# A change to a kernel

A Trainium2 kernel in Tile. Each change is traced through the code before it is run; then its result is given, and at the end why.

## The inputs

From the reference program:

~~~python
D_MODEL = 1024
BATCH = 1
SEQ = 256
DEPTH = 2
N_MIXERS = 2
HEAD_SIZE = 64
N_HEADS = D_MODEL // HEAD_SIZE
DECAY_LORA = 64
ICLR_LORA = 64
GATE_LORA = 160
GN_EPS = 64e-5
LRU_WIDTH = D_MODEL
LRU_BLOCK = 256
LRU_BLOCKS = LRU_WIDTH // LRU_BLOCK
CONV_WIDTH = 4
LRU_C = 8.0
D_FF = 7 * D_MODEL // 2
N_EXPERTS = 8
TOP_K = 2
NORM_EPS = 1e-6
N_RWKV = (DEPTH + 1) // 2
N_LRU = DEPTH // 2
N_DENSE = (DEPTH + 1) // 2
N_MOE = DEPTH // 2
kernel_name = 'hybrid_rwkv7_rglru_moe_adaln'
_drawn_inputs = setup_inputs
def setup_inputs(seed: int = 0) -> dict:
    key = jax.random.key(seed)
    counter = [0]
    def nxt():
        counter[0] += 1
        return jax.random.fold_in(key, counter[0])
    def nrm(shape, scale):
        return jax.random.normal(nxt(), shape, jnp.float32) * scale
    def unif(shape, lo, hi):
        return jax.random.uniform(nxt(), shape, jnp.float32, lo, hi)
    D, F, E, W = D_MODEL, D_FF, N_EXPERTS, LRU_WIDTH
    NR, NL, ND, NM = N_RWKV, N_LRU, N_DENSE, N_MOE
    u = unif((NL, W), 0.9, 0.999)
    a_base = u ** (1.0 / LRU_C)
    lam = jnp.log(a_base) - jnp.log1p(-a_base)
    return {
        'x': nrm((BATCH, SEQ, D), 1.0),
        'c': nrm((BATCH, D), 1.0),
        'ada_w': nrm((DEPTH, D, 6 * D), 0.1 * D ** -0.5),
        'ada_b': nrm((DEPTH, 6 * D), 0.01),
        'norm_g': 1.0 + nrm((DEPTH, 2, D), 0.05),
        'final_g': 1.0 + nrm((D,), 0.05),
        'rwkv_mu': unif((NR, 6, D), 0.0, 1.0),
        'rwkv_w_rkv': nrm((NR, 3, D, D), D ** -0.5),
        'rwkv_w_o': nrm((NR, D, D), D ** -0.5),
        'rwkv_w0': unif((NR, D), -6.0, -1.0),
        'rwkv_w1': nrm((NR, D, DECAY_LORA), 0.1 * D ** -0.5),
        'rwkv_w2': nrm((NR, DECAY_LORA, D), 0.1 * DECAY_LORA ** -0.5),
        'rwkv_a0': nrm((NR, D), 0.1),
        'rwkv_a1': nrm((NR, D, ICLR_LORA), D ** -0.5),
        'rwkv_a2': nrm((NR, ICLR_LORA, D), 0.1 * ICLR_LORA ** -0.5),
        'rwkv_g1': nrm((NR, D, GATE_LORA), D ** -0.5),
        'rwkv_g2': nrm((NR, GATE_LORA, D), GATE_LORA ** -0.5),
        'rwkv_k_k': 0.85 + nrm((NR, D), 0.05),
        'rwkv_k_a': 1.0 + nrm((NR, D), 0.05),
        'rwkv_r_k': nrm((NR, N_HEADS, HEAD_SIZE), 0.1),
        'rwkv_gn_w': 1.0 + nrm((NR, D), 0.05),
        'rwkv_gn_b': nrm((NR, D), 0.01),
        'lru_w_in': nrm((NL, D, 2 * W), D ** -0.5),
        'lru_conv_w': nrm((NL, CONV_WIDTH, W), CONV_WIDTH ** -0.5),
        'lru_conv_b': nrm((NL, W), 0.01),
        'lru_w_gates': nrm((NL, LRU_BLOCKS, LRU_BLOCK, 2 * LRU_BLOCK), LRU_BLOCK ** -0.5),
        'lru_b_gates': nrm((NL, LRU_BLOCKS, 2 * LRU_BLOCK), 0.01),
        'lru_lam': lam,
        'lru_w_out': nrm((NL, W, D), W ** -0.5),
        'ffn_w_gu': nrm((ND, D, 2 * F), D ** -0.5),
        'ffn_w_d': nrm((ND, F, D), F ** -0.5),
        'moe_w_router': nrm((NM, D, E), D ** -0.5),
        'moe_b_router': nrm((NM, E), 0.01),
        'moe_w_gu': nrm((NM, E, D, 2 * F), D ** -0.5),
        'moe_w_d': nrm((NM, E, F, D), F ** -0.5),
    }
def setup_inputs(seed=0):
    import zlib
    import numpy as np
    out = dict(_drawn_inputs(seed))
    spreads = {}
    factors = {'rwkv_w1': 8.0,
     'rwkv_w2': 8.0,
     'rwkv_gn_b': 2.911,
     'lru_b_gates': 24.279,
     'moe_b_router': 3.216}
    for name, (base, spread) in spreads.items():
        noise = np.random.default_rng([zlib.crc32(name.encode()), seed]).standard_normal(out[name].shape)
        drawn = base * np.exp(spread * noise) if base else spread * noise
        out[name] = __import__('jax').numpy.asarray(drawn.astype(out[name].dtype))
    for name, factor in factors.items():
        out[name] = (out[name] * factor).astype(out[name].dtype)
    return out
~~~

## The kernel

This version passes the check below. Parts that the changes do not touch are left out, as marked.

~~~python
import math
from contextlib import ExitStack
import concourse.bass as bass
import concourse.tile as tile
from concourse import mybir
F32 = mybir.dt.float32
F32R = mybir.dt.float32r
BF16 = mybir.dt.bfloat16
I32 = mybir.dt.int32
AF = mybir.ActivationFunctionType
ALU = mybir.AluOpType
AX = mybir.AxisListType
PSUM = bass.MemoryType.PSUM
P = 128
D = 1024
T = 256
KT = D // P
H = 16
# ... lines 19 to 22 left out
CAP = 128
KAPPA = math.exp(-0.5)
# ... lines 25 to 30 left out
VC = {n: 8 * i for i, n in enumerate(_VECS)}
# ... lines 32 to 43 left out
class Stream:
# ... lines 45 to 51 left out
    def add(self, ap, ncols, hook=None, whole=False, cut=False):
        o = 0
        while o < ncols:
            w = min(self.rcols, ncols - o)
            if hook is not None or whole:
                self.items.append(("hook" if hook else "whole", ap, o, w, hook))
            else:
                for q in range(0, w, self.pcols):
                    self.items.append(("cut" if cut else "piece", ap, o, w, q))
            o += w
# ... lines 62 to 66 left out
    def grow(self, pool, at=0):
# ... lines 68 to 79 left out
    def _emit(self, k):
        nc = self.nc
        kind, ap, o, w, x = self.items[k]
        if kind in ("hook", "whole"):
            rt = self.raw()
# ... lines 85 to 105 left out
    def next(self):
        while True:
            k = self.used
            self.used += 1
            seen = sum(1 for t in self.items[k + 1:self.emitted] if t[0] != "hook")
            while self.emitted < len(self.items) and (self.emitted <= k or seen < self.ahead):
                if self.emitted > k and self.items[self.emitted][0] != "hook":
                    seen += 1
                self._emit(self.emitted)
                self.emitted += 1
            r = self.out.pop(k)
            if r is not None:
                return r
class RawQueue:
    def __init__(self, nc, pool, bufs):
        self.nc, self.pool, self.bufs = nc, pool, bufs
        self.items, self.tiles, self.used = [], [], 0
    def add(self, ap):
        self.items.append(ap)
# ... lines 125 to 130 left out
    def next(self):
        self.load(self.used + self.bufs)
        self.used += 1
        return self.tiles[self.used - 1]
def overflow(tc, io, raw, mod, hh, hl, posm, msk, cmb, xt, gt2, iota, ident):
    nc = tc.nc
    V, S, TE = nc.vector, nc.scalar, nc.tensor
    with ExitStack() as ox:
        op = ox.enter_context(tc.tile_pool(name="ovf", bufs=1))
        pg = ox.enter_context(tc.tile_pool(name="psOv", bufs=1, space=PSUM))
# ... lines 141 to 200 left out
def kernel_body(tc, io, out, dbg=None):
    nc = tc.nc
    dbg = dbg or {}
    V, S, G, TE = nc.vector, nc.scalar, nc.gpsimd, nc.tensor
    def mm(o, l, r, start, stop):
        TE.matmul(o, l, r, start=start, stop=stop)
# ... lines 207 to 210 left out
    def dump(name, ap):
        if name in dbg:
            nc.sync.dma_start(dbg[name], ap)
    ctx = ExitStack()
    with ctx:
# ... lines 216 to 218 left out
        def vc(n, j):
            return vec[:, VC[n] + j:VC[n] + j + 1]
        ident = vec[:, VC["ident"]:VC["ident"] + P]
        cst = cp.tile([P, NCST], F32, name="cst")
        def cc(n, w):
            return cst[:, CC[n]:CC[n] + w]
        mask, tri, iota, smask = cc("mask", 256).rearrange("p (j t) -> p j t", j=2), cc("tri", 128), cc("iota", 128), cc("smask", 256)
        lt8 = cc("lt8", 64).rearrange("p (a b) -> p a b", a=8)
        ind = cc("ind", 256).rearrange("p (c h) -> p c h", c=8)
# ... lines 228 to 240 left out
        condr = cp.tile([P, D], F32, name="condr")
        mods = cp.tile([P, 12, 8], F32, name="mods")
        def mod(l, seg, ct=None):
            m = l * 6 + seg
            return mods[:, m, :] if ct is None else mods[:, m, ct:ct + 1]
        def ada_cols(rt, l, seg, c0, n, behind=None):
            dst = mod(l, seg)
            for z in range(n):
                src = rt[:, z * D:(z + 1) * D]
                ins = V.scalar_tensor_tensor(src, src, 1.0, condr, ALU.mult, ALU.mult, accum_out=dst[:, c0 + z:c0 + z + 1])
                if behind is not None:
                    order(tc, ins, behind[1])
            cs = slice(c0, c0 + n)
            col = lambda nm: vec[:, VC[nm] + c0:VC[nm] + c0 + n]
            V.scalar_tensor_tensor(dst[:, cs], dst[:, cs], 0.0 if seg in (0, 3) else 1.0, col(f"b{l}{seg}"), ALU.add, ALU.add)
            if seg in (1, 4):
                V.tensor_tensor(dst[:, cs], dst[:, cs], col(f"ng{l}{seg // 4}"), ALU.mult)
        def ada(st, l, seg):
            st.add(io["ada"][l, seg], KT * D, lambda rt, o, w: ada_cols(rt, l, seg, o // D, w // D, st.behind))
        def rows(cols, dst, pool, psp, ptag, nm, dtag="diag", dbufs=1, pbufs=None):
            for half in range(2):
                dg = pool.tile([P, 512], F32, tag=dtag, name=f"dg{nm}{half}", bufs=dbufs)
                V.tensor_tensor(dg.rearrange("p (a b) -> p a b", a=4), ident[:, None, :].broadcast_to([P, 4, P]),
                                cols[:, half * 4:half * 4 + 4, None].broadcast_to([P, 4, P]), ALU.mult)
                ps = psp.tile([P, 512], F32, tag=ptag, name=f"rw{nm}{half}", bufs=pbufs)
                mm(ps, ones, dg, True, True)
                S.copy(dst[:, half * 512:(half + 1) * 512], ps)
        def rstd(pool, src, junk, nm):
            ss = pool.tile([P, 1], F32, tag="ssq", name="ssq" + nm)
            S.activation(junk, src, AF.Square, accum_out=ss)
            S.activation(ss, ss, AF.Sqrt, bias=eps_n, scale=1.0 / D)
            V.reciprocal(ss, ss)
            return ss
        def rstd_halves(ssh):
            rs = ssh[:, 0:1]
            V.tensor_tensor(rs, rs, ssh[:, 1:2], ALU.add)
            S.activation(rs, rs, AF.Sqrt, bias=eps_n, scale=1.0 / D)
# ... lines 278 to 281 left out
        def add_half(pool, nm, i, n, ps, gtr, ssh, bufs=None):
            sl = slice(n * 512, (n + 1) * 512)
            tmp = pool.tile([P, 512], F32, tag="rtmp", name=f"rt{nm}{n}{i}", bufs=bufs)
            a = V.tensor_tensor(tmp, ps, gtr[:, sl], ALU.mult)
            V.tensor_tensor(xt[:, i, sl], xt[:, i, sl], tmp, ALU.add)
            return a, S.activation(tmp, xt[:, i, sl], AF.Square, accum_out=ssh[:, n:n + 1])
        def norm_t(pool, psp, ptag, nm, i, ssh):
            xn = pool.tile([P, D], F32, tag="xn", name=f"xn{nm}{i}")
            rs = rstd_halves(ssh)
            S.activation(xn[:, 0:512], xt[:, i, 0:512], AF.Copy, scale=rs)
            V.tensor_scalar(xn[:, 512:D], xt[:, i, 512:D], rs, None, ALU.mult)
            pss = []
            for c2 in range(2):
                ps = psp[c2].tile([P, 4, P], F32, tag=ptag[c2], name=f"ntp{nm}{i}{c2}")
                for q in range(4):
                    ct = c2 * 4 + q
                    TE.transpose(ps[:, q, :], xn[:, ct * P:(ct + 1) * P], ident)
                pss.append(ps)
            return pss
        def norm_m(pool, nm, i, pss, xh, xl, l, seg):
            tk = slice(i * P, (i + 1) * P)
            for c2, ps in enumerate(pss):
                h = [pool.tile([P, 2, P], F32, tag=f"hsp{z}", name=f"hsp{nm}{i}{c2}{z}", bufs=2) for z in range(2)]
                for z in range(2):
                    ct = c2 * 4 + 2 * z
                    V.tensor_scalar(h[0][:, z, :], ps[:, 2 * z, :], mod(l, seg + 1, ct), mod(l, seg, ct), ALU.mult, ALU.add)
                    S.activation(h[1][:, z, :], ps[:, 2 * z + 1, :], AF.Identity, bias=mod(l, seg, ct + 1),
                                 scale=mod(l, seg + 1, ct + 1))
                for z in range(2):
                    cs = slice(c2 * 4 + z, c2 * 4 + 4, 2)
                    a = S.copy(xh[:, cs, tk], h[z])
                    b = V.tensor_tensor(xl[:, cs, tk], h[z], xh[:, cs, tk].bitcast(F32), ALU.subtract)
            return a, b
        xpool = ctx.enter_context(tc.tile_pool(name="xp", bufs=1, side="right"))
        hp = ctx.enter_context(tc.tile_pool(name="xhl", bufs=1, side="right"))
        xt = xpool.tile([P, 2, D], F32, name="xt")
        wkr = ExitStack()
        raw = wkr.enter_context(tc.tile_pool(name="rawA", bufs=4, side="right"))
        psx = ExitStack()
# ... lines 321 to 326 stand in the diff
        pk = rk.enter_context(tc.tile_pool(name="wkk", bufs=2, side="right"))
        r3 = ExitStack()
        p3 = r3.enter_context(tc.tile_pool(name="wk3", bufs=1, side="right"))
        r4 = ExitStack()
        p4 = r4.enter_context(tc.tile_pool(name="wk4", bufs=1, side="right"))
        wk = ExitStack()
        pl = wk.enter_context(tc.tile_pool(name="wkl", bufs=1))
        q = RawQueue(nc, raw, 4)
        for z in range(4):
            q.add(io["ada"][0, 1, :, z * 2048:(z + 1) * 2048])
            q.add(io["ada"][0, 0, :, z * 2048:(z + 1) * 2048])
# ... lines 338 to 353 stand in the diff
            rt = q.next()
            ada_cols(rt, 0, seg, 2 * z, 2)
        nc.sync.dma_start(vec, io["vec"])
        nc.sync.dma_start(condr, io["c"].broadcast_to([P, D]))
        q.load(1)
        nc.sync.dma_start(xt, x_src)
        q.load(2)
        S.activation(condr, condr, AF.Silu)
        hT = p3.tile([P, KT, T + 1], F32, name="hT")
        xx = pmv.tile([P, KT, T], F32, name="xx")
        V.memset(hT[:, :, 0:1], 0.0)
        Lw = p4.tile([P, KT, 288], F32, name="Lw")
        nc.sync.dma_start(Lw, io["lora1"].rearrange("p (k n) -> p k n", k=KT))
        q.load(4)
        indT = p2.tile([32, KT, P], F32, name="indT", bufs=1)
        wa2 = pk.tile([P, D], F32, name="wa2", bufs=1)
        Lm = p4.tile([P, KT, 288], F32, name="Lm")
        for j, o, w in ((3, 0, 64), (4, 64, 64), (5, 128, 160)):
            m = VC[f"mu{j}"]
            G.tensor_tensor(Lm[:, :, o:o + w], Lw[:, :, o:o + w], vec[:, m:m + 8, None].broadcast_to([P, KT, w]), ALU.mult)
        hid = pk.tile([P, 2, T], F32, name="hid", bufs=1)
        G.memset(hid, 0.0)
        s2 = cp.tile([P, 8], F32, name="s2")
# ... lines 377 to 381 left out
        S.activation(z1, z1, AF.Exp, scale=-1.0)
# ... lines 383 to 394 left out
        bgh = vec[:, VC["bg"]:VC["bg"] + 16]
        V.tensor_scalar(bgh, bgh, 0.5, None, ALU.mult)
        xnT = []
        xn0 = [p4.tile([P, D], F32, name=f"xn0{i}") for i in range(2)]
        for i in range(2):
            rs = rstd(p4, xt[:, i, :], xn0[i], f"n0{i}")
            S.activation(xn0[i], xt[:, i, :], AF.Copy, scale=rs)
        for c2 in range(4):
            ps = pa.tile([P, 2, T], F32, tag=("kr", "y")[c2 % 2], name=f"ntp0{c2}")
            for z in range(2):
                ct = 2 * c2 + z
                for i in range(2):
                    TE.transpose(ps[:, z, i * P:(i + 1) * P], xn0[i][:, ct * P:(ct + 1) * P], ident)
            xnT.append(ps)
        kh = hp.tile([P, KT, T], F32R, tag="xh", name="kh")
        kl = hp.tile([P, KT, T], F32R, tag="xl", name="kl")
        def mixf(dst, j, ct):
            V.scalar_tensor_tensor(dst, xx[:, ct, :], vc(f"mu{j}", ct), hT[:, ct, 1:], ALU.mult, ALU.add)
        def mixsplit(j, nm, xh, xl, ct):
            tmp = pk.tile([P, T], F32, tag="mtmp", name=f"mt{nm}{ct}")
            mixf(tmp, j, ct)
            S.copy(xh[:, ct, :], tmp)
            V.tensor_tensor(xl[:, ct, :], tmp, xh[:, ct, :].bitcast(F32), ALU.subtract)
        lp = [pa.tile([P, 288], F32, tag="big", name=f"lp{i}") for i in range(2)]
        for z in range(4):
            ada_step(1, z)
            ada_step(0, z)
# ... lines 422 to 424 left out
            if z == 2:
                nc.sync.dma_start(indT, io["indT"].rearrange("h (c p) -> h c p", c=KT))
            for y in range(2):
                ct = 2 * z + y
                S.activation(hT[:, ct, 1:], xnT[z][:, y, :], AF.Identity, bias=mod(0, 0, ct), scale=mod(0, 1, ct))
                V.tensor_tensor(xx[:, ct, :], hT[:, ct, :T], hT[:, ct, 1:], ALU.subtract)
                mixsplit(1, "k", kh, kl, ct)
                for i in range(2):
                    mm(lp[i], hT[:, ct, 1 + i * P:1 + (i + 1) * P], Lw[:, ct, :], ct == 0, False)
                for i in range(2):
                    mm(lp[i], xx[:, ct, i * P:(i + 1) * P], Lm[:, ct, :], False, ct == KT - 1)
        dump("hT", hT)
        hs = [p4.tile([P, 288], F32, name=f"hs{i}") for i in range(2)]
        sg1 = pl.tile([P, T], F32, name="sg1")
        sg2 = pl.tile([32, T], F32, name="sg2")
        psw = pa.tile([P, T], F32, tag="tp", name="psw", bufs=1)
        psg = pa.tile([P, 2, T], F32, tag="ss", name="psg", bufs=1)
        for i in range(2):
            tk = slice(i * P, (i + 1) * P)
            S.copy(hs[i], lp[i])
            TE.transpose(psw[:, tk], hs[i][:, 0:P], ident)
            TE.transpose(psg[:, 0, tk], hs[i][:, P:2 * P], ident)
            TE.transpose(psg[0:32, 1, tk], hs[i][:, 2 * P:288], ident)
        S.activation(hid[0:64, 0, :], psw[0:64, :], AF.Tanh)
        S.copy(hid[64:128, 1, :], psw[64:128, :])
        S.activation(sg1, psg[:, 0, :], AF.Tanh, scale=0.5)
        S.activation(sg2, psg[0:32, 1, :], AF.Tanh, scale=0.5)
        V.tensor_scalar(sg1, sg1, 0.5, 0.5, ALU.mult, ALU.add)
        V.tensor_scalar(sg2, sg2, 0.5, 0.5, ALU.mult, ALU.add)
        hw0 = p2.tile([P, 4, 8], F32, name="hw0", bufs=1)
        V.tensor_scalar(hw0[:, 0, :], vec[:, VC["w0"]:VC["w0"] + 8], 0.5, None, ALU.mult)
        V.tensor_scalar(hw0[:, 1, :], vec[:, VC["a0"]:VC["a0"] + 8], 0.5, None, ALU.mult)
# ... lines 457 to 463 stand in the diff
        AR = pma.tile([P, KT, 2, 4, 64], F32, name="AR")
# ... lines 465 to 473 stand in the diff
        for c2 in range(4):
            ps = pa.tile([P, 2, T], F32, tag="kr", name=f"psk{c2}")
            rt = q.next()
            for z in range(2):
                ct = 2 * c2 + z
                wh = pk.tile([P, D], F32R, tag="wh", name=f"wkh{ct}")
                wl = pk.tile([P, D], F32R, tag="wl", name=f"wkl{ct}")
                src = rt[:, z * D:(z + 1) * D]
                S.copy(wh, src)
                V.tensor_tensor(wl, src, wh.bitcast(F32), ALU.subtract)
# ... lines 484 to 503 stand in the diff
        scl = pma.tile([P, KT, 4], F32, name="scl")
        for i in range(2):
            V.tensor_copy(scl[:, :, 2 * i:2 * i + 2], AR[:, :, i, 0:4:3, 63])
        rn = p2.tile([32, T], F32, name="rn", bufs=1)
# ... lines 508 to 514 stand in the diff
        BKt = pm.tile([P, KT, 4, 128], F32, name="BKt")
        MT = pm.tile([P, H, 4, 128], F32, name="MT")
# ... lines 517 to 607 stand in the diff
                rt = q.next()
                for kk in range(4):
# ... lines 610 to 619 stand in the diff
            ur = slice(64, 128) if par == 0 else slice(0, 64)
            for g in range(2):
# ... lines 622 to 652 stand in the diff
                V.tensor_copy(Xf[u0:u0 + 32, nh * 16:(nh + 1) * 16, 32:64], px[u0:u0 + 32])
        sv.close()
        mvx.close()
        yx = ExitStack()
        py_ = yx.enter_context(tc.tile_pool(name="yT", bufs=1, side="right"))
        yT = [py_.tile([P, KT, P], F32, name=f"yT{i}") for i in range(2)]
        ch = ExitStack()
        pc = ch.enter_context(tc.tile_pool(name="chp", bufs=2, side="right"))
        Sb = [[pc.tile([P, 4, 2, 64], F32, name=f"Sb{g}{z}", bufs=1) for z in range(2)] for g in range(2)]
        for g in range(2):
# ... lines 663 to 673 stand in the diff
            G.tensor_tensor(gv[:, i, :], gv[:, i, :], gn[:, 0:D], ALU.mult)
        Sc = [None, None]
        ys = {}
        def y_mm(c):
            par = c % 2
            tr = slice(64 * par, 64 * par + 64)
            for g in range(2):
# ... lines 681 to 687 stand in the diff
                else:
                    V.tensor_tensor(d, d, ps[tr], ALU.add)
        yn = {}
        def gnorm(i):
            b8 = lambda a: a[:, :, None].broadcast_to([P, 8, 64])
            for g in range(2):
                yc = ys[i, g]
                mu = pc.tile([P, 8], F32, tag="gmu", name=f"gmu{i}{g}")
                va = pc.tile([P, 8], F32, tag="gva", name=f"gva{i}{g}")
                y2 = pc.tile([P, 8, 64], F32, tag="y2", name=f"y2{i}{g}", bufs=1)
                V.tensor_reduce(mu, yc, AX.X, ALU.add)
                V.tensor_scalar(mu, mu, 1.0 / 64, None, ALU.mult)
                V.tensor_tensor(yc, yc, b8(mu), ALU.subtract)
                S.activation(y2, yc, AF.Square)
                V.tensor_reduce(va, y2, AX.X, ALU.add)
                S.activation(va, va, AF.Sqrt, bias=eps_g, scale=1.0 / 64)
                V.reciprocal(va, va)
                V.tensor_tensor(yc, yc, b8(va), ALU.mult)
                ycf = yc.rearrange("p h v -> p (h v)")
                cols = slice(g * 512, g * 512 + 512)
                V.tensor_tensor(ycf, ycf, gv[:, i, cols], ALU.mult)
                V.tensor_tensor(ycf, ycf, bg[:, i, cols], ALU.add)
                yn[i, g] = ycf
        def ytr(i):
            for g in range(2):
                pt = pa.tile([P, 4, P], F32, tag="big", name=f"ypt{i}{g}")
                for z in range(4):
                    TE.transpose(pt[:, z, :], yn[i, g][:, z * P:(z + 1) * P], ident)
                S.copy(yT[i][:, g * 4:g * 4 + 4, :], pt)
        for c in range(4):
            i, par = c // 2, c % 2
            ur, tr = (slice(64, 128), slice(0, 64))[::1 - 2 * par]
            pu0 = []
            for g in range(2):
                if par == 0:
                    ys[i, g] = pc.tile([P, 8, 64], F32, tag=f"ys{g}", name=f"ys{c}{g}")
                if c > 0:
                    sp = pa.tile([P, 8, 64], F32, tag="kr", name=f"as{c}{g}")
                    for m2 in range(4):
                        mm(sp[:, 2 * m2:2 * m2 + 2, :], pair(g * 4 + m2, c), Sc[g][:, m2, :, :], True, True)
                u0 = u0v[ur, i, g * 8:g * 8 + 8, :]
                if c > 0:
                    V.tensor_tensor(u0, u0, sp[ur], ALU.add)
                    S.copy(ys[i, g][tr], sp[tr])
                pu0.append(u0)
            if c > 0:
                y_mm(c - 1)
            if 0 < c < 3:
                for g in range(2):
                    for m in range(2):
                        pr = slice(64 * m, 64 * m + 64)
                        sb = scl[pr, g * 4:g * 4 + 4, c:c + 1].broadcast_to([64, 4, 64])
                        V.tensor_tensor(Sb[g][c % 2][pr, :, m, :], Sc[g][pr, :, m, :], sb, ALU.mult)
            for g in range(2):
                ps = pa.tile([P, 8, 64], F32, tag="big", name=f"v{c}{g}")
                for m in range(8):
# ... lines 744 to 759 stand in the diff
                    if c == 0:
                        (S.copy if m == 0 else V.tensor_copy)(Sn[pr, :, m, :], sps[pr])
# ... lines 762 to 769 stand in the diff
        wo = [q.next() for _ in range(4)]
        ytr(1)
        ch.close()
        pm_x.close()
        wk.close()
        rawB = ctx.enter_context(tc.tile_pool(name="rawB", bufs=5))
        spB = ctx.enter_context(tc.tile_pool(name="spB", bufs=4))
        st = Stream(tc, [rawB] * 5, [spB] * 4, 4096, 1024, 3)
        st.add(io["ffn_gu"][0], 4096)
        st.fill()
        xh = hp.tile([P, KT, T], F32R, tag="xh", name="fxh")
        xl = hp.tile([P, KT, T], F32R, tag="xl", name="fxl")
        op_ = yx.enter_context(tc.tile_pool(name="wop", bufs=2, side="right"))
        gtr = op_.tile([P, D], F32, name="gtr", bufs=1)
        rows(mod(0, 2), gtr, op_, pa, "kr", "g1")
        pss = []
        preload(AF.Sqrt)
        for i in range(2):
            for n in range(2):
                po = pa.tile([P, 512], F32, tag="y", name=f"po{n}{i}")
                for k in range(KT):
                    mm(po, yT[i][:, k, :], wo[2 * n + k // 4][:, (k % 4) * 512:(k % 4 + 1) * 512], k == 0, k == KT - 1)
                add_half(op_, "w", i, n, po, gtr, ssq[:, 1, i, :], 1)
            pss.append(norm_t(op_, (pa, pa), (("big", "big"), ("kr", "kr"))[i], "n1", i, ssq[:, 1, i, :]))
        for i in range(2):
            st.behind = norm_m(op_, "n1", i, pss[i], xh, xl, 0, 3)
        psx.close()
        yx.close()
        wkr.close()
        dump("x1", xt)
        if dbg.get("stop") == 1:
            return
        rw = ctx.enter_context(tc.tile_pool(name="rw", bufs=1, side="right"))
# ... lines 803 to 806 left out
        nc.sync.dma_start(br, io["b_router"].broadcast_to([P, E]))
        sx = ExitStack()
        spX = sx.enter_context(tc.tile_pool(name="spX", bufs=1, side="right"))
        st.parts([spX] + [spB] * 4, 4)
        fx = ExitStack()
        pf = fx.enter_context(tc.tile_pool(name="ffn", bufs=1))
        pb = fx.enter_context(tc.tile_pool(name="ffn2", bufs=2))
        pg = fx.enter_context(tc.tile_pool(name="psG", bufs=3, space=PSUM))
        pd = fx.enter_context(tc.tile_pool(name="psD", bufs=1, space=PSUM))
        gtr = pf.tile([P, D], F32, name="gtr2")
# ... lines 817 to 822 left out
        def ffn_gu(fb):
            ps = pg.tile([P, 2, T], F32, tag="g", name=f"fgu{fb}")
            for kh in range(2):
                wh, wl = st.next()
                for z in range(2):
                    for k4 in range(4):
                        k = kh * 4 + k4
                        o = k4 * 256 + z * P
                        mm3(ps[:, z, :], wh[:, o:o + P], wl[:, o:o + P], xh[:, k, :], xl[:, k, :],
# ... lines 832 to 834 left out
        for j in range(8):
# ... lines 836 to 839 left out
            if j > 0:
                ada(st, *segs[j - 1])
                st.add(io["ffn_d"][j - 1], 4096)
        hq = {}
        def ffn_act(fb, ps):
# ... lines 845 to 850 left out
            S.copy(hh, hm)
            V.tensor_tensor(hl, hm, hh.bitcast(F32), ALU.subtract)
            hq[fb] = (hh, hl)
        for j in range(8):
# ... lines 855 to 858 left out
            if 0 < j < 7:
                for q in range(4):
                    fb = 4 * (j - 1) + q
                    hh, hl = hq.pop(fb)
                    ffn_down(fb, hh, hl, st.next())
            if j == 4:
                rows(mod(0, 5), gtr, pb, pg, "g", "g2")
        V.tensor_tensor(wrs, wr, mod(1, 4)[:, :, None].broadcast_to([P, KT, E]), ALU.mult)
# ... lines 867 to 880 left out
        xh = hp.tile([P, KT, T], F32R, tag="xh", name="lxh")
        xl = hp.tile([P, KT, T], F32R, tag="xl", name="lxl")
        for i in range(2):
            tk = slice(i * P, (i + 1) * P)
            for n in range(2):
# ... lines 886 to 889 left out
                sq = add_half(pb, "f", i, n, acc[2 * i + n], gtr, ssq[:, 2, i, :])[1]
# ... lines 891 to 903 left out
        rp = rx.enter_context(tc.tile_pool(name="rt", bufs=1, side="right"))
        lx = ExitStack()
        pf = lx.enter_context(tc.tile_pool(name="lru", bufs=1))
        pb = lx.enter_context(tc.tile_pool(name="lru2", bufs=2))
        lpx = ExitStack()
        pg = lpx.enter_context(tc.tile_pool(name="psL", bufs=4, space=PSUM))
        po_ = lpx.enter_context(tc.tile_pool(name="psLo", bufs=1, space=PSUM))
# ... lines 911 to 930 left out
        for c2 in range(4):
# ... lines 932 to 938 left out
        rt = st.next()
        for n in range(4):
            cs = slice(2 * n, 2 * n + 2)
# ... lines 942 to 961 left out
        for n in range(4):
            cs = slice(2 * n, 2 * n + 2)
# ... lines 964 to 973 left out
        for c2 in range(4):
            ps = lin("g", c2)
            cs = slice(2 * c2, 2 * c2 + 2)
# ... lines 977 to 1001 left out
        hh = hp.tile([P, 2, D], F32R, tag="xh", name="mhh")
        hl = hp.tile([P, 2, D], F32R, tag="xl", name="mhl")
# ... lines 1004 to 1032 left out
        for i in range(2):
            sq = finish(i, 0, pg, "g")[1]
# ... lines 1035 to 1047 left out
        for i in range(2):
            for q in range(2):
                lo_mm(i, 1, 2 + q, last[q])
            tmp, sq = finish(i, 1, *((pg, "g"), (po_, "o00"))[i])
# ... lines 1052 to 1122 left out
        px = ctx.enter_context(ExitStack())
# ... lines 1124 to 1167 left out
        def gu_half(e, ps):
            xs = xg[e // 2]
            for q in range(4):
                wh, wl = st.next()
                for kk in range(2):
                    k = 2 * q + kk
                    cs = slice((e % 2) * CAP, (e % 2) * CAP + CAP)
# ... lines 1175 to 1284 left out
    io = {}
# ... lines 1286 to 1305 left out
    for ct in range(8):
# ... lines 1307 to 1356 left out
    io = {n: nc.dram_tensor(n, a.shape, mybir.dt.from_np(a.dtype), kind="ExternalInput").ap() for n, a in arrays.items()}
# ... lines 1358 to 1362 left out
~~~

## The check

Each version is built for the chip and then run in the instruction-level simulator with its race detector on. The run must end, and the outputs must be finite and agree with the reference within bounds. A version can fail by a data race, a semaphore race, a deadlock, NaN or inf, wrong values, a read of memory that it has not written, or a refusal by the build. The simulator fills memory that was never written with NaN and refuses most reads of bytes that still belong to an earlier tile. Tile gives a tile its slot at its first write; tiles of one tag take their slots in the order in which the code first writes them, while other ready work may be reordered; a deadlock over slots is found when the kernel is built. The race detector takes semaphore waits and drains, with what follows from them, as order. Queue order serves between TensorE's matmuls and transposes, except in the row-tile case below; on another engine it does not order a compute instruction's write after an earlier compute instruction's read, whatever the distance. It also counts as data races, when nothing orders them, two engines on one PSUM bank and 32-partition quadrant, reads included; two matmuls from different row tiles of one tiling mode into one bank and quadrant; and two Pool instructions in which different Q7 cores both read or both write the same 16 partitions, the cores being counted from each operand's start partition. A wait on an engine's compute instruction covers its earlier compute instructions. Most reads of SBUF or PSUM bytes last written under another tensor's name are refused, padding included.

## Change 1, to the kernel above

~~~diff
--- before.py
+++ after.py
@@ -321,6 +321,8 @@
         pa = psx.enter_context(tc.tile_pool(name="psA", bufs=2, space=PSUM))
         mvx = ExitStack()
         pmv = mvx.enter_context(tc.tile_pool(name="wkv", bufs=1, side="right"))
+        sv = ExitStack()
+        psv = sv.enter_context(tc.tile_pool(name="slv", bufs=1, side="right"))
         r2 = ExitStack()
         p2 = r2.enter_context(tc.tile_pool(name="wk2", bufs=2, side="right"))
         rk = ExitStack()
@@ -338,16 +340,15 @@
         for z in range(4):
             q.add(io["w_k"][:, z * 2048:(z + 1) * 2048])
             q.add(io["ada"][0, 2, :, z * 2048:(z + 1) * 2048])
-        for z in range(5):
-            if z < 4:
-                q.add(io["w_r"][:, z * 2048:(z + 1) * 2048])
-            if z > 0:
-                for seg in (3, 4):
-                    q.add(io["ada"][0, seg, :, (z - 1) * 2048:z * 2048])
+        for z in range(4):
+            q.add(io["w_r"][:, z * 2048:(z + 1) * 2048])
         for z in range(4):
             q.add(io["w_v"][:, z * 2048:(z + 1) * 2048])
         q.add(io["lora_g2"])
         q.add(io["gn"].rearrange("r d -> (r d)")[None, :].broadcast_to([P, 2 * D]))
+        for seg in (3, 4):
+            for z in range(4):
+                q.add(io["ada"][0, seg, :, z * 2048:(z + 1) * 2048])
         for z in range(4):
             q.add(io["w_o"][:, z * 2048:(z + 1) * 2048])
         def ada_step(seg, z):
@@ -457,7 +458,7 @@
         V.tensor_scalar(hw0[:, 2, :], vec[:, VC["k_a"]:VC["k_a"] + 8], 0.5, None, ALU.mult)
         V.tensor_scalar(hw0[:, 3, :], vec[:, VC["k_a"]:VC["k_a"] + 8], -0.5, 1.0, ALU.mult, ALU.add)
         r4.close()
-        rm = p2.tile([P, KT, T], F32, name="rm", bufs=1)
+        rm = psv.tile([P, KT, T], F32, tag="s0", name="rm")
         vm = xx
         pm_x = ExitStack()
         pma = pm_x.enter_context(tc.tile_pool(name="wka", bufs=1))
@@ -465,9 +466,9 @@
         def pair(ct, c, p0=0, p1=P):
             x = 2 * (c % 2)
             return AR[p0:p1, ct, c // 2, x:x + 2, :].rearrange("p x t -> p (x t)")
-        kT = p2.tile([P, KT, T], F32, name="kT", bufs=1)
-        Ei = p2.tile([P, KT, T], F32, name="Ei", bufs=1)
-        th = p2.tile([P, KT, T], F32, name="th", bufs=1)
+        kk0 = psv.tile([P, KT, T], F32, tag="s1", name="kk0")
+        kp = p2.tile([P, KT, T], F32, name="kp", bufs=1)
+        BKa = p2.tile([P, KT, 2, 4, 64], F32, name="BKa", bufs=1)
         ss = pa.tile([32, T], F32, tag="ss", name="ss", bufs=1)
         c4 = lambda ap: ap.rearrange("p (c t) -> p c t", c=4)
         ij = lambda ap: ap.rearrange("p (i j t) -> p i j t", i=2, j=2)
@@ -484,20 +485,28 @@
                 for k in range(KT):
                     mm3(ps[:, z, :], wh[:, k * P:(k + 1) * P], wl[:, k * P:(k + 1) * P], kh[:, k, :], kl[:, k, :],
                         k == 0, k == KT - 1)
-                S.copy(kT[:, ct, :], ps[:, z, :])
+                S.activation(kk0[:, ct, :], ps[:, z, :], AF.Copy, scale=vc("k_k", ct))
                 sq = pk.tile([P, T], F32, tag="sq", name=f"sq{ct}")
-                S.activation(sq, kT[:, ct, :], AF.Square, scale=vc("k_k", ct))
+                S.activation(sq, kk0[:, ct, :], AF.Square)
                 mm(ss, ind[:, ct, :], sq, ct == 0, ct == KT - 1)
                 pwa = pa.tile([P, 2, T], F32, tag="y", name=f"pwa{ct}")
                 mm(pwa.rearrange("p a t -> p (a t)"), wa2[:, ct * P:(ct + 1) * P], hid.rearrange("p a t -> p (a t)"), True, True)
                 sg = pk.tile([P, T], F32, tag="sg", name=f"sg{ct}")
                 S.activation(sg, pwa[:, 0, :], AF.Tanh, bias=hw0[:, 0, ct:ct + 1], scale=0.5)
-                S.activation(th[:, ct, :], pwa[:, 1, :], AF.Tanh, bias=hw0[:, 1, ct:ct + 1], scale=0.5)
+                th = pk.tile([P, T], F32, tag="th", name=f"th{ct}")
+                S.activation(th, pwa[:, 1, :], AF.Tanh, bias=hw0[:, 1, ct:ct + 1], scale=0.5)
                 V.tensor_scalar(sg, sg, 0.5, 0.5, ALU.mult, ALU.add)
                 cs = pk.tile([P, T], F32, tag="cs", name=f"cs{ct}")
                 V.tensor_tensor_scan(cs, smask, sg, 0.0, ALU.mult, ALU.add)
                 S.activation(AR[:, ct, :, 0:4:3, :], ij(cs), AF.Exp, scale=-KAPPA)
-                S.activation(Ei[:, ct, :], cs, AF.Exp, scale=KAPPA)
+                Ei = pk.tile([P, T], F32, tag="Ei", name=f"Ei{ct}")
+                S.activation(Ei, cs, AF.Exp, scale=KAPPA)
+                S.activation(kp[:, ct, :], th, AF.Identity, scale=hw0[:, 2, ct:ct + 1], bias=hw0[:, 3, ct:ct + 1])
+                V.tensor_tensor(kp[:, ct, :], kp[:, ct, :], ps[:, z, :], ALU.mult)
+                V.tensor_tensor(BKa[:, ct, :, 0:4:3, :], ij(kp[:, ct, :]), ij(Ei), ALU.mult)
+                V.scalar_tensor_tensor(BKa[:, ct, :, 1:3, :].rearrange("p i x t -> p i (x t)"),
+                                       th.rearrange("p (i a) -> p i a", i=2), 1.0, Ei.rearrange("p (i a) -> p i a", i=2), ALU.add, ALU.mult)
+                S.activation(kp[:, ct, :], kp[:, ct, :], AF.Copy, scale=vc("r_k", ct))
                 mixf(rm[:, ct, :], 0, ct)
                 mixf(vm[:, ct, :], 2, ct)
             ada_step(2, c2)
@@ -508,7 +517,6 @@
         V.tensor_scalar(rn, ss, 1e-24, None, ALU.max)
         S.activation(rn, rn, AF.Sqrt)
         V.reciprocal(rn, rn)
-        dump("kT", kT)
         r3.close()
         rk.close()
         pm = pm_x.enter_context(tc.tile_pool(name="wkm", bufs=1))
@@ -517,91 +525,117 @@
         bons = p2.tile([32, T], F32, name="bons", bufs=1)
         bonT = pm.tile([P, 2, H], F32, name="bonT")
         bon = pa.tile([32, T], F32, tag="ss", name="bon", bufs=1)
-        psr = {}
-        def r_mm(c2):
-            psr[c2] = pa.tile([P, 2, T], F32, tag="kr", name=f"psr{c2}")
-            rt = q.next()
+        mask2 = cc("mask", 256)
+        KO, RO = (64, 0), (0, 64)
+        def two(tl, c2, x):
+            return tl[:, 2 * c2:2 * c2 + 2, :, x, :].rearrange("p a i x t -> p (a i) x t")
+        f2 = lambda ap: ap.rearrange("p a (i x t) -> p (a i) x t", i=2, x=2)
+        psr, rts = {}, {}
+        def r_mm(ct):
+            c2, z = divmod(ct, 2)
+            if z == 0:
+                psr[c2] = pa.tile([P, 2, T], F32, tag="kr", name=f"psr{c2}")
+                rts[c2] = q.next()
+            for k in range(KT):
+                mm(psr[c2][:, z, :], rts[c2][:, z * D + k * P:z * D + (k + 1) * P], rm[:, k, :], k == 0, k == KT - 1)
+        def r_out(c2):
+            V.tensor_tensor(two(AR, c2, slice(0, 4, 3)), f2(psr[c2]), two(AR, c2, slice(0, 4, 3)), ALU.mult)
+            kc = kp[:, 2 * c2:2 * c2 + 2, :]
+            V.tensor_tensor(kc, psr[c2], kc, ALU.mult)
+            for ct in (2 * c2, 2 * c2 + 1):
+                mm(bon, ind[:, ct, :], kp[:, ct, :], ct == 0, ct == KT - 1)
+        def bkc(ct, c, p0=0, p1=P):
+            return BKa[p0:p1, ct, c // 2, 2 * (c % 2):2 * (c % 2) + 2, :].rearrange("p j t -> p (j t)")
+        rnbs = {}
+        def rnb_mm(c2):
+            rnbs[c2] = pa.tile([P, 2, T], F32, tag="y", name=f"rnb{c2}")
+            for z in range(2):
+                mm(rnbs[c2][:, z, :], indT[:, 2 * c2 + z, :], rn, True, True)
+        def kk_out(c2):
+            kkn = p2.tile([P, 2, T], F32, tag="kkn", name=f"kkn{c2}")
+            V.tensor_tensor(kkn, kk0[:, 2 * c2:2 * c2 + 2, :], rnbs[c2], ALU.mult)
+            kv = f2(kkn)
+            S.copy(two(AR, c2, slice(1, 3))[:, :, :, 0], kv[:, :, :, 0])
+            V.tensor_tensor(two(AR, c2, slice(1, 3))[:, :, :, 1:64], kv[:, :, :, 1:64],
+                            two(AR, c2, slice(0, 4, 3))[:, :, :, 0:63], ALU.mult)
+            bv = two(BKa, c2, slice(1, 3)).rearrange("p a x t -> p a (x t)")
+            V.scalar_tensor_tensor(bv, bv, -0.5, kv.rearrange("p a x t -> p a (x t)"), ALU.mult, ALU.mult)
+        def prod(c2, ko, between=None):
+            x = slice(1, 3) if ko else slice(0, 4, 3)
+            m4 = mask2.rearrange("p (x t) -> p x t", x=4)[:, x, :]
+            ps = [pa.tile([P, 2, 2, 2, 64], F32, tag="big", name=f"psa{c2}{ko}{h}") for h in range(2)]
             for z in range(2):
                 ct = 2 * c2 + z
-                for k in range(KT):
-                    mm(psr[c2][:, z, :], rt[:, z * D + k * P:z * D + (k + 1) * P], rm[:, k, :], k == 0, k == KT - 1)
-        def bkc(BK, c, p0=0, p1=P):
-            return BK[p0:p1, c // 2, 2 * (c % 2):2 * (c % 2) + 2, :].rearrange("p j t -> p (j t)")
-        r_mm(0)
+                for c in range(4):
+                    i, par = divmod(c, 2)
+                    for h in range(2):
+                        pr = slice(64 * h, 64 * h + 64)
+                        mm(ps[h][:, z, i, par, :], bkc(ct, c, 64 * h, 64 * h + 64), AR[pr, ct, i, (3 * par, 1 + par)[ko], :], True, True)
+            for h in range(2):
+                for z in range(2):
+                    V.tensor_tensor(MT[:, 4 * c2 + 2 * z + h].rearrange("p (i j) (x t) -> p i (j x) t", i=2, x=2)[:, :, x, :],
+                                    ps[h][:, z], m4[:, None, :, :].broadcast_to([P, 2, 2, 64]), ALU.mult)
+                    if between is not None:
+                        between(1)
+        def keys(ct):
+            for c in range(4):
+                S.activation(bkc(ct, c), bkc(ct, c), AF.Copy, scale=scl[:, ct, c:c + 1])
+            pst = pa.tile([P, 4, P], F32, tag="tp", name=f"pst{ct}", bufs=1)
+            for c in range(4):
+                TE.transpose(pst[:, c, :], bkc(ct, c), ident)
+            S.copy(BKt[:, ct, :, :], pst)
+        rnb_mm(0)
+        rnb_mm(1)
+        kk_out(0)
+        kk_out(1)
         for c2 in range(4):
-            if c2 < 3:
-                r_mm(c2 + 1)
-            for z in range(2):
-                ct = 2 * c2 + z
-                r_ps = psr[c2][:, z, :]
-                kp = p2.tile([P, T], F32, tag="kp", name=f"kp{ct}")
-                S.activation(kp, th[:, ct, :], AF.Identity, scale=hw0[:, 2, ct:ct + 1], bias=hw0[:, 3, ct:ct + 1])
-                V.tensor_tensor(kp, kp, kT[:, ct, :], ALU.mult)
-                rnb = pa.tile([P, T], F32, tag="y", name=f"rnb{ct}")
-                mm(rnb, indT[:, ct, :], rn, True, True)
-                kkn = p2.tile([P, T], F32, tag="kkn", name=f"kkn{ct}")
-                V.scalar_tensor_tensor(kkn, kT[:, ct, :], vc("k_k", ct), rnb, ALU.mult, ALU.mult)
-                bb = p2.tile([P, T], F32, tag="bb", name=f"bb{ct}")
-                V.scalar_tensor_tensor(bb, th[:, ct, :], 1.0, kkn, ALU.add, ALU.mult)
-                S.copy(AR[:, ct, :, 1:3, 0], ij(kkn)[:, :, :, 0])
-                V.tensor_tensor(AR[:, ct, :, 1:3, 1:64], ij(kkn)[:, :, :, 1:64], AR[:, ct, :, 0:4:3, 0:63], ALU.mult)
-                BK = p2.tile([P, 2, 4, 64], F32, tag="BK", name=f"BK{ct}")
-                V.scalar_tensor_tensor(BK[:, :, 1:3, :], ij(bb), -0.5, ij(Ei[:, ct, :]), ALU.mult, ALU.mult)
-                V.tensor_tensor(BK[:, :, 0:4:3, :], ij(kp), ij(Ei[:, ct, :]), ALU.mult)
-                d = AR[:, ct, :, 0:4:3, :]
-                V.tensor_tensor(d, ij(r_ps), d, ALU.mult)
-                rkb = p2.tile([P, T], F32, tag="rkb", name=f"rkb{ct}")
-                V.scalar_tensor_tensor(rkb, r_ps, vc("r_k", ct), kp, ALU.mult, ALU.mult)
-                mm(bon, ind[:, ct, :], rkb, ct == 0, ct == KT - 1)
-                for h in range(2):
-                    p0 = 64 * h
-                    psa = pa.tile([P, 4, P], F32, tag="big", name=f"psa{ct}{h}")
-                    for c in range(4):
-                        mm(psa[:, c, :], bkc(BK, c, p0, p0 + 64), pair(ct, c, p0, p0 + 64), True, True)
-                    V.tensor_tensor(MT[:, 2 * ct + h, :, :].rearrange("p (i j) t -> p i j t", i=2),
-                                    psa.rearrange("p (i j) t -> p i j t", i=2),
-                                    mask[:, None, :, :].broadcast_to([P, 2, 2, P]), ALU.mult)
-                for c in range(4):
-                    S.activation(bkc(BK, c), bkc(BK, c), AF.Copy, scale=scl[:, ct, c:c + 1])
-                pst = pa.tile([P, 4, P], F32, tag="tp", name=f"pst{ct}", bufs=1)
-                for c in range(4):
-                    TE.transpose(pst[:, c, :], bkc(BK, c), ident)
-                S.copy(BKt[:, ct, :, :], pst)
-            ada_step(3, c2)
-            ada_step(4, c2)
-        S.copy(bons, bon)
-        for i in range(2):
-            ps = pa.tile([P, 32], F32, tag="tp", name=f"psb{i}", bufs=1)
-            TE.transpose(ps, bons[:, i * P:(i + 1) * P], ident[0:32, 0:32])
-            S.copy(bonT[:, i, :], ps[:, 0:H])
-        r2.close()
-        px_ = pm_x.enter_context(tc.tile_pool(name="wkx", bufs=1))
-        Xf = px_.tile([P, 32, 64], F32, name="Xf")
-        UV = px_.tile([P, 4, H, 64], F32, name="UV")
-        gv = px_.tile([P, 2, D], F32, name="gv")
-        G.memset(Xf, 0.0)
-        KO, RO = (64, 0), (0, 64)
-        for c in range(4):
-            G.memset(UV[64:128, c, :, :] if c % 2 == 0 else UV[0:64, c, :, :], 0.0)
-        sv = ExitStack()
-        psv = sv.enter_context(tc.tile_pool(name="slv", bufs=1, side="right"))
-        Tw = psv.tile([P, 32, 32], F32, name="Tw")
-        tm = psv.tile([P, 1024], F32, name="tm")
-        T1 = psv.tile([P, 32, 32], F32, name="T1")
-        Xd = psv.tile([P, 32, 32], F32, name="Xd")
+            r_mm(c2)
+            prod(c2, 1)
+            if c2 < 2:
+                rnb_mm(c2 + 2)
+                kk_out(c2 + 2)
+            if c2 % 2 == 1:
+                r_out(c2 // 2)
+        s0 = psv.tile([P, 2, 32, 32], F32, tag="s0", name="s0")
+        s1 = psv.tile([P, 2, 32, 32], F32, tag="s1", name="s1")
+        Tw, T1, Xd = s1[:, 0], s0[:, 0], s0[:, 1]
+        tm = s1[:, 1].rearrange("p a b -> p (a b)")
         for q4 in range(4):
             par, blk, r0 = 1 - q4 // 2, q4 % 2, 32 * q4
             src = MT[r0:r0 + 32, :, par::2, KO[par] + blk * 32:KO[par] + blk * 32 + 32].rearrange("p h c t -> p t h c")
             V.transpose(Tw[r0:r0 + 32, :, :], src)
         V.memset(Tw.rearrange("p a b -> p (a b)")[:, 0:1024:33], 1.0)
-        for s in range(1, 31):
-            n = 31 - s
-            tv = tm[:, 0:n * s].rearrange("p (a b) -> p a b", a=n)
-            V.tensor_tensor(tv, Tw[:, s + 1:32, s:s + 1].broadcast_to([P, n, s]),
-                            Tw[:, s:s + 1, 0:s].broadcast_to([P, n, s]), ALU.mult)
-            V.tensor_tensor(Tw[:, s + 1:32, 0:s], Tw[:, s + 1:32, 0:s], tv, ALU.add)
-        V.transpose(T1.rearrange("p n j -> p j n"), Tw.rearrange("p t j -> p j t"))
-        V.transpose(Xd.rearrange("p n t -> p t n"), Tw)
+        def substitute():
+            for s in range(1, 31):
+                n = 31 - s
+                tv = tm[:, 0:n * s].rearrange("p (a b) -> p a b", a=n)
+                V.tensor_tensor(tv, Tw[:, s + 1:32, s:s + 1].broadcast_to([P, n, s]),
+                                Tw[:, s:s + 1, 0:s].broadcast_to([P, n, s]), ALU.mult)
+                V.tensor_tensor(Tw[:, s + 1:32, 0:s], Tw[:, s + 1:32, 0:s], tv, ALU.add)
+                yield
+        sub = substitute()
+        def steps_of(n):
+            for _ in range(n):
+                next(sub, None)
+        UVt = [hp.tile([P, 2, H, 64], F32, tag=t, name=f"UV{t}") for t in ("xh", "xl")]
+        UV = lambda c: UVt[c // 2][:, c % 2]
+        for c in range(4):
+            G.memset(UV(c)[64:128] if c % 2 == 0 else UV(c)[0:64], 0.0)
+        def rest(c2):
+            prod(c2, 0, steps_of)
+            for z in range(2):
+                keys(2 * c2 + z)
+        r_mm(4)
+        rest(0)
+        r_mm(5)
+        rest(1)
+        r_out(2)
+        r_mm(6)
+        rest(2)
+        r_mm(7)
+        steps_of(2)
+        r_out(3)
+        steps_of(2)
         for n in range(2):
             pv = [pa.tile([P, 512], F32, tag=("kr", "y")[i], name=f"psv{i}{n}") for i in range(2)]
             for half in range(2):
@@ -610,10 +644,26 @@
                     k = 4 * half + kk
                     for i in range(2):
                         mm(pv[i], vm[:, k, i * P:(i + 1) * P], rt[:, kk * 512:(kk + 1) * 512], k == 0, k == KT - 1)
+                if n == 0 and half == 0:
+                    rest(3)
+                    S.copy(bons, bon)
+                    for i in range(2):
+                        ps = pa.tile([P, 32], F32, tag="tp", name=f"psb{i}", bufs=1)
+                        TE.transpose(ps, bons[:, i * P:(i + 1) * P], ident[0:32, 0:32])
+                        S.copy(bonT[:, i, :], ps[:, 0:H])
+                steps_of(4)
             for i in range(2):
                 v8 = pv[i].rearrange("p (h v) -> p h v", h=8)
-                S.copy(UV[0:64, 2 * i, n * 8:(n + 1) * 8, :], v8[0:64])
-                S.copy(UV[64:128, 2 * i + 1, n * 8:(n + 1) * 8, :], v8[64:128])
+                S.copy(UV(2 * i)[0:64, n * 8:(n + 1) * 8, :], v8[0:64])
+                S.copy(UV(2 * i + 1)[64:128, n * 8:(n + 1) * 8, :], v8[64:128])
+        steps_of(30)
+        r2.close()
+        V.transpose(T1.rearrange("p n j -> p j n"), Tw.rearrange("p t j -> p j t"))
+        V.transpose(Xd.rearrange("p n t -> p t n"), Tw)
+        px_ = pm_x.enter_context(tc.tile_pool(name="wkx", bufs=1))
+        Xf = px_.tile([P, 32, 64], F32, name="Xf")
+        gv = px_.tile([P, 2, D], F32, name="gv")
+        G.memset(Xf, 0.0)
         u0v = px_.tile([P, 2, H, 64], F32, name="u0v")
         for c in range(4):
             i, par = c // 2, c % 2
@@ -622,31 +672,25 @@
                 ps = pa.tile([P, 8, 64], F32, tag="y", name=f"u{c}{g}")
                 for m in range(8):
                     h = g * 8 + m
-                    mm(ps[ur, m, :], MT[:, h, c, KO[par]:KO[par] + 64], UV[:, c, h, :], True, True)
+                    mm(ps[ur, m, :], MT[:, h, c, KO[par]:KO[par] + 64], UV(c)[:, h, :], True, True)
                 S.copy(u0v[ur, i, g * 8:g * 8 + 8, :], ps[ur])
-        G2 = q.next()
-        for i in range(2):
-            for n in range(2):
-                ps = pa.tile([P, 512], F32, tag="kr", name=f"psgv{i}{n}")
-                mm(ps, sg1[:, i * P:(i + 1) * P], G2[:, n * 512:(n + 1) * 512], True, False)
-                mm(ps, sg2[:, i * P:(i + 1) * P], G2[0:32, 1024 + n * 512:1024 + (n + 1) * 512], False, True)
-                S.copy(gv[:, i, n * 512:(n + 1) * 512], ps)
-        Q = psv.tile([P, 32, 32], F32, name="Q")
+        Q = px_.tile([P, 32, 32], F32, name="Q")
         for nh in range(2):
             for par in range(2):
                 u0 = 64 * (1 - par)
-                pq = pa.tile([P, 16, 32], F32, tag="big", name=f"pq{par}{nh}")
+                pq = pa.tile([P, 16, 32], F32, tag=("big", "kr")[par], name=f"pq{par}{nh}")
                 for m in range(16):
                     n = nh * 16 + m
                     mm(pq[u0 + 32:u0 + 64, m, :], MT[u0:u0 + 32, n // 2, 2 * (n % 2) + par, KO[par] + 32:KO[par] + 64],
                        T1[u0:u0 + 32, n, :], True, True)
                 V.tensor_copy(Q[u0 + 32:u0 + 64, nh * 16:(nh + 1) * 16, :], pq[u0 + 32:u0 + 64])
+        for nh in range(2):
             for q4 in (2, 3, 0, 1):
                 r0, blk, nn = 32 * q4, q4 % 2, slice(nh * 16, nh * 16 + 16)
                 S.copy(Xf[r0:r0 + 32, nn, blk * 32:blk * 32 + 32], Xd[r0:r0 + 32, nn, :])
             for par in range(2):
                 u0 = 64 * (1 - par)
-                px = pa.tile([P, 16, 32], F32, tag="big", name=f"px{par}{nh}")
+                px = pa.tile([P, 16, 32], F32, tag=("big", "kr")[par], name=f"px{par}{nh}")
                 for m in range(16):
                     n = nh * 16 + m
                     mm(px[u0:u0 + 32, m, :], Q[u0 + 32:u0 + 64, n, :], Xd[u0 + 32:u0 + 64, n, :], True, True)
@@ -663,11 +707,17 @@
             for z in range(2):
                 G.memset(Sb[g][z], 0.0)
         bg = pc.tile([P, 2, D], F32, name="bg", bufs=1)
+        G2 = q.next()
         gn = q.next()
-        for i in range(2):
+        def gate(i):
+            for n in range(2):
+                ps = pa.tile([P, 512], F32, tag="y", name=f"psgv{i}{n}")
+                mm(ps, sg1[:, i * P:(i + 1) * P], G2[:, n * 512:(n + 1) * 512], True, False)
+                mm(ps, sg2[:, i * P:(i + 1) * P], G2[0:32, 1024 + n * 512:1024 + (n + 1) * 512], False, True)
+                S.copy(gv[:, i, n * 512:(n + 1) * 512], ps)
             for pp in range(2):
                 pr = slice(64 * pp, 64 * pp + 64)
-                G.tensor_tensor(bg[pr, i, :].rearrange("p (h v) -> p h v", h=H), UV[pr, 2 * i + pp, :, :],
+                G.tensor_tensor(bg[pr, i, :].rearrange("p (h v) -> p h v", h=H), UV(2 * i + pp)[pr],
                                 bonT[pr, i, :, None].broadcast_to([64, H, 64]), ALU.mult)
             G.tensor_tensor(bg[:, i, :], bg[:, i, :], gn[:, D:2 * D], ALU.add)
             G.tensor_tensor(bg[:, i, :], bg[:, i, :], gv[:, i, :], ALU.mult)
@@ -681,7 +731,7 @@
                 ps = pa.tile([P, 8, 64], F32, tag="y", name=f"y{c}{g}")
                 for m in range(8):
                     h = g * 8 + m
-                    mm(ps[tr, m, :], MT[:, h, c, RO[par]:RO[par] + 64], UV[:, c, h, :], True, True)
+                    mm(ps[tr, m, :], MT[:, h, c, RO[par]:RO[par] + 64], UV(c)[:, h, :], True, True)
                 d = ys[c // 2, g][tr]
                 if c == 0:
                     S.copy(d, ps[tr])
@@ -744,16 +794,16 @@
                     mm(ps[ur, m, :], Xf[ur, 2 * (g * 8 + m) + i, :], pu0[g][:, m, :], True, True)
                 h8 = slice(g * 8, g * 8 + 8)
                 if g == 0:
-                    S.copy(UV[ur, c, h8, :], ps[ur])
+                    S.copy(UV(c)[ur, h8, :], ps[ur])
                 else:
-                    V.tensor_copy(UV[ur, c, h8, :], ps[ur])
+                    V.tensor_copy(UV(c)[ur, h8, :], ps[ur])
             for g in range(2):
                 if c == 3:
                     continue
                 sps = pa.tile([P, 4, 64], F32, tag=("ss", "tp")[g], name=f"s{c}{g}", bufs=1)
                 for m in range(8):
                     ct, p0 = g * 4 + m // 2, 64 * (m % 2)
-                    mm(sps[p0:p0 + 64, m // 2, :], BKt[:, ct, c, p0:p0 + 64], UV[:, c, g * 8 + m, :], True, True)
+                    mm(sps[p0:p0 + 64, m // 2, :], BKt[:, ct, c, p0:p0 + 64], UV(c)[:, g * 8 + m, :], True, True)
                 Sn = Sb[g][c % 2]
                 for m in range(2):
                     pr = slice(64 * m, 64 * m + 64)
@@ -762,8 +812,13 @@
                     else:
                         V.tensor_tensor(Sn[pr, :, m, :], sps[pr], Sn[pr, :, m, :], ALU.add)
                 Sc[g] = Sn
+            if c < 2:
+                gate(c)
             if c == 2:
                 gnorm(0)
+        for seg in (3, 4):
+            for z in range(4):
+                ada_step(seg, z)
         y_mm(3)
         ytr(0)
         gnorm(1)
~~~

### Trace

1. Hunks in order.
- The right-side pool `slv` (`psv`) now opens earlier, between `wkv` and `wk2`.
- The raw queue moves segs 3 and 4 behind `gn`.
- `rm` moves to `psv` tag `s0`. `kT`, `Ei`, `th` are replaced by `kk0` (tag `s1`), `kp`, `BKa`, and by per-ct `th`, `Ei` in `wkk`.
- The w_k loop now forms `kp`, `BKa` and `kk0`.
- The main loop splits into `r_mm`, `r_out`, `rnb_mm`, `kk_out`, `prod`, `keys`. The triangular substitution becomes a generator on `s1`. `UV` becomes two `hp` tiles under tags `xh`/`xl`.
- `Xf`, `gv`, `Q` are created later in `px_`; pq/px tags become big/kr.
- The gate work moves into `gate(i)`, on tag `y`; segs 3 and 4 run after the chunk loop.

2. Queue order. After w_k and ada 2, `r_mm` calls `q.next()` only at `z == 0`: ct 0, 2, 4, 6 take w_r 0..3. The value loop takes w_v 0..3, then `G2`, `gn`, then `for seg in (3, 4): for z` takes eight, then four `wo`. This matches the adds.

3. Raw slots, four of them. With G2 at index g, `gn = q.next()` loads through g+4, which needs a slot that one of the tiles g to g+3 gives up, while G2 is read later in `gate(0)` and `gate(1)`. Is that a slot cycle? At worst the g+4 DMA (seg 3, z=2) waits for G2's release, which needs the `psgv` matmuls. Those need sg1, sg2, G2 and a `y` bank, none fed by g+4, whose first reader is `ada_step(3, 2)` after the loop. No printed DMA between them is needed by the gate. The first `ada_step` loads g+5, in the code after gn's last read in `gate(1)`. No cycle.

4. Pool nesting. Right-side closes run r4, r3, rk, r2, sv, mvx, the reverse of the opens. The last `kp`, `BKa`, `rn`, `bons` uses (`rest(3)`, the bons transposes) precede `r2.close()`; `Xd` and `T1` are last read before `sv.close()`.

5. Space. The old `wk2` held 32 KiB of rm, kT, Ei, th, 12 KiB of small rotating tags and about 6 KiB of others. The new one holds kp 8, BKa 16, kkn 4 and the same others, with 16 in `slv`: equal. `wkk` gains th and Ei, 4 KiB. The printed right pools at the lora stage come to 8+16+32+8+16+34+34+8+29, about 185 KiB, plus 2 KiB of `wkl` and the constants. The constants pool is partly left out, so the total cannot be closed; the growth is small. Later, `wkx` loses 16 KiB of UV and gains 4 KiB of Q.

6. The w_k loop. `kp` is (th·hw2+hw3)·k with k read from PSUM, one PSUM input. `BKa` x=0,3 gets kp·Ei before `kp` is scaled by r_k; x=1,2 gets (th+1)·Ei. The `ps[:, z, :]` read by Vector waits on `pwa`, whose matmul stands before the z=1 matmuls into that bank, so no loop forms. `sq` is the square of k·k_k, as before.

7. Algebra later. `bv = bv * -0.5 * kv` gives -0.5(th+1)·Ei·kkn, the old BK middle. `r_out` multiplies psr into `kp`, the old rkb. `kk_out` must read undisturbed decays in AR 0,3: calls 0 and 1 stand before the loop, 2 and 3 at c2=0 and 1, and `r_out(0)` comes only at the end of c2=1. `scl` was copied earlier still. Order holds.

8. Index views. `two` merges a (stride 512) with i (256); `f2` merges 256 with 128. x=0,3 pairs with parities 0,1, and x=1,2 likewise. In `prod`, ko=1 uses AR 1+par and ko=0 uses 3·par; MT's (j x) positions 1,2 equal KO (64 for par 0, 0 for par 1), and 0,3 equal RO. The mask viewed as four 64s selects the same positions. Head 4·c2+2z+h is 2ct+h. All four ko=1 products precede the `Tw` transposes, and these read only KO columns.

9. ko=0 needs r: `rest(0)`, `rest(1)` follow `r_out(0)`, `r_out(1)`; `rest(2)` follows `r_out(2)`; `rest(3)` follows `r_out(3)`. `keys` scales BKa in place only after both products of that ct.

10. PSUM. kr 2, y 2, big 2, tp 1, ss 1 give 8 banks. psr[2] takes psr[0]'s bank after `r_out(0)`; psr[3] takes psr[1]'s after `r_out(1)`; pv kr tiles follow `r_out(2)` and `r_out(3)`. rnb 0 and 1 fill y; 2 and 3 follow their kk_out reads. `prod` puts row half h into its own tile `ps[h]`, so row tiles 0 and 64 never share a bank. The Trainium skill's PSUM page says different row tiles may not write one bank at once; reuse passes through Vector reads. `bon` keeps ss from `r_out(0)` to `S.copy(bons, bon)`, with start at ct 0 and stop at ct 7.

11. Is a reused slot read before it is written? `s1` is first written by the Tw transposes, after kk0's last read in `kk_out(3)`; four quadrants of 32×32 fill Tw, and `tm` is written before each read. `s0` (T1, Xd) is first written after `steps_of(30)`, with rm last read in `r_mm(7)`; both transposes fill it. Steps: 4+4+4+2+2, then 4 in rest(3) and 4×4, covering 30; surplus calls return None.

12. UV. kh and kl are last read in w_k; both tags are 8 KiB. Even c: memset 64:128 and values 0:64; odd c the reverse, so every row has a writer before the u matmuls. `gate(i)` reads the value half, which the u copies to `UV(c)[ur]` never touch. fxh/fxl come after the last UV read in `y_mm(3)`.

13. Pool cores. GPSIMD instructions are no barrier between Q7 cores, by the skill's GPSIMD page. UV memsets starting at 64 against the full `Xf` memset write partitions 64..127 from different cores. The old code issued that same pair in the other order with no data edge. That is not a proof; Tile's semaphore generation is said to cover synchronisation, but its handling of this hazard is not printed. A small risk stays.

14. Q and px. All Q halves are written before px reads them, in the rows read; Xf's memset precedes its copies. `gnorm(0)` at c=2 follows `gate(0)`, and `gnorm(1)` follows `gate(1)`. mod(0,3) and mod(0,4) are first read in `norm_m` after the moved ada steps.

15. Nothing found fails. The riskiest new access is the DMA that may have to wait for G2's slot and stands ahead of G2's reads, closed by `gate` depending on nothing behind that DMA. The Pool memset pair and the unprinted constants total leave residual doubt. The forecast is a pass.

Verdict before the run: it passes the check (chance of passing: 80 in 100).

### Result

The version passed the check.

## Why change 1 passed

A near version failed with a data race:

~~~text
PsumBankConflict: PSUM bank conflict (core 0): PE WRITE(psa01_833) and the earlier PE WRITE(psa01_833) both use PSUM bank 4, partitions 0-31, and nothing orders them: the earlier instruction is PE instruction #287 and engine PE is only synchronized with PE instructions through #278. PSUM collision: two Tensor Engine matmuls from different row tiles (stationary operands at SBUF partitions 0 and 64, tiling mode 64x128) write the same PSUM bank quadrant (partitions 0-127 and 0-127) without ordering. The PE array runs different row tiles of one tiling mode concurrently; on trn2 this is NRT error 1004 (PSUM_COLLISION) at 4 or more fp32 columns per matmul and silently wrong sums at 1-2 columns.
[cut]
~~~

From that version to this one (the hunks that bear on the fault; 2 others are left out):

~~~diff
--- before.py
+++ after.py
@@ -561,18 +561,21 @@
             bv = two(BKa, c2, slice(1, 3)).rearrange("p a x t -> p a (x t)")
             V.scalar_tensor_tensor(bv, bv, -0.5, kv.rearrange("p a x t -> p a (x t)"), ALU.mult, ALU.mult)
-        def prod(ct, ko, between=None):
-            ps = pa.tile([P, 2, 2, 2, 64], F32, tag="big", name=f"psa{ct}{ko}")
-            for h in range(2):
+        def prod(c2, ko, between=None):
+            x = slice(1, 3) if ko else slice(0, 4, 3)
+            m4 = mask2.rearrange("p (x t) -> p x t", x=4)[:, x, :]
+            ps = [pa.tile([P, 2, 2, 2, 64], F32, tag="big", name=f"psa{c2}{ko}{h}") for h in range(2)]
+            for z in range(2):
+                ct = 2 * c2 + z
                 for c in range(4):
                     i, par = divmod(c, 2)
-                    pr = slice(64 * h, 64 * h + 64)
-                    mm(ps[:, h, i, par, :], bkc(ct, c, 64 * h, 64 * h + 64), AR[pr, ct, i, (3 * par, 1 + par)[ko], :], True, True)
-            x = slice(1, 3) if ko else slice(0, 4, 3)
-            m4 = mask2.rearrange("p (x t) -> p x t", x=4)[:, x, :]
+                    for h in range(2):
+                        pr = slice(64 * h, 64 * h + 64)
+                        mm(ps[h][:, z, i, par, :], bkc(ct, c, 64 * h, 64 * h + 64), AR[pr, ct, i, (3 * par, 1 + par)[ko], :], True, True)
             for h in range(2):
-                V.tensor_tensor(MT[:, 2 * ct + h].rearrange("p (i j) (x t) -> p i (j x) t", i=2, x=2)[:, :, x, :], ps[:, h],
-                                m4[:, None, :, :].broadcast_to([P, 2, 2, 64]), ALU.mult)
-                if between is not None and h == 0:
-                    between(1)
+                for z in range(2):
+                    V.tensor_tensor(MT[:, 4 * c2 + 2 * z + h].rearrange("p (i j) (x t) -> p i (j x) t", i=2, x=2)[:, :, x, :],
+                                    ps[h][:, z], m4[:, None, :, :].broadcast_to([P, 2, 2, 64]), ALU.mult)
+                    if between is not None:
+                        between(1)
         def keys(ct):
             for c in range(4):
@@ -588,6 +591,5 @@
         for c2 in range(4):
             r_mm(c2)
-            prod(2 * c2, 1)
-            prod(2 * c2 + 1, 1)
+            prod(c2, 1)
             if c2 < 2:
                 rnb_mm(c2 + 2)
~~~

The place where it could most easily have broken is `prod`, where two K=64 matmul groups run on different row tiles: `h == 0` takes stationary rows 0–63, `h == 1` rows 64–127. Each tile `[P, 2, 2, 2, 64]` holds 512 fp32, exactly one 2 KiB bank.

The near version made one tile, `name=f"psa{ct}{ko}"`, and wrote both halves into it through `ps[:, h, i, par, :]`. Its message names `psa01_833`, that is ct 0, ko 1: two PE writes to bank 4, stationary operands at partitions 0 and 64, mode 64x128. The earlier write is #287, and PE is synchronized only through #278. Queue order does not serve across row tiles of one tiling mode in one bank and quadrant. The check, the message and the PSUM page agree on that rule.

The passing line `ps = [pa.tile([P, 2, 2, 2, 64], ...) for h in range(2)]`, with the write to `ps[h][:, z, i, par, :]`, gives each row half its own bank and fills it with the two ct of the pair instead. The half-0 and half-1 matmuls may then overlap freely. A bank is reused only after the Vector multiplies into `MT` have read it. The kernel before the change had the same protection: one `psa{ct}{h}` per half.

The trace in hindsight. The forecast was right. Step 10 decided it: "`prod` puts row half h into its own tile `ps[h]`", with bank reuse behind Vector reads. The near run shows that this is the deciding separation. 

Recounted: 36 step calls before `steps_of(30)` for 30 needed, eight PSUM banks, and `wk2` at 50 KiB before against 34 plus 16 in `slv` now.

Step 5 rested on the left-out constants and step 3 partly on the left-out body of `q.load`; the build and the run settle both. Step 13's doubt over the Pool memsets is settled for the simulator only; a chip was not run.

To carry over. When matmuls with K below 128 are regrouped into shared PSUM tiles, check the stationary start partition of every writer of each bank: different row tiles of one tiling mode that would write the same bank and quadrant need separate banks, a wait or an explicit drain, because TensorE queue order does not serve between them.
